# A change to a kernel

A Trainium2 kernel in Tile. Each change is traced through the code before it is run; then its result is given, and at the end why.

## The inputs

From the reference program:

~~~python
D_MODEL = 2048
BATCH = 1
SEQ = 512
DEPTH = 1
CTX_LEN = 256
GRID_W = 64
HEAD_DIM = 128
DA_HEADS = 8
DA_HALF = HEAD_DIM // 2
MLA_HEADS = 8
MLA_NOPE = 128
MLA_ROPE = 64
MLA_V = 128
Q_RANK = 384
KV_RANK = 256
ROPE_DIM = 64
ROPE_BASE = 10000.0
D_FF = 5632
CONV_W = 3
N_MOD = 6
EPS = 1e-6
Q_BLOCK = 128
DA_WIDTH = DA_HEADS * HEAD_DIM
MLA_WIDTH = MLA_HEADS * MLA_V
MIX_WIDTH = DA_WIDTH + MLA_WIDTH
MLA_QK = MLA_NOPE + MLA_ROPE
IN_WIDTH = 3 * DA_WIDTH + Q_RANK + KV_RANK + MLA_ROPE
DA_SCALE = 1.0 / math.sqrt(DA_HALF)
MLA_SCALE = 1.0 / math.sqrt(MLA_QK)
kernel_name = "hybrid_diffattn_mla_convffn_dit_layer"
_drawn_inputs = setup_inputs
def setup_inputs(seed: int = 0) -> dict:
    key = jax.random.key(seed)
    ks = jax.random.split(key, 24)
    f32 = jnp.float32
    def nrm(k, shape, fan_in, gain=1.0):
        return (gain * fan_in ** -0.5) * jax.random.normal(k, shape, f32)
    def gain(k, shape):
        return 1.0 + 0.05 * jax.random.normal(k, shape, f32)
    L = DEPTH
    return {
        "x": jax.random.normal(ks[0], (BATCH, SEQ, D_MODEL), f32),
        "c": jax.random.normal(ks[1], (BATCH, D_MODEL), f32),
        "ctx": jax.random.normal(ks[2], (BATCH, CTX_LEN, D_MODEL), f32),
        "c_ctx": jax.random.normal(ks[3], (D_MODEL,), f32),
        "w_ada": nrm(ks[4], (L, D_MODEL, N_MOD * D_MODEL), D_MODEL, 0.5),
        "b_ada": 0.02 * jax.random.normal(ks[5], (L, N_MOD * D_MODEL), f32),
        "norm1_w": gain(ks[6], (L, D_MODEL)),
        "w_in": nrm(ks[7], (L, D_MODEL, IN_WIDTH), D_MODEL),
        "q_norm_w": gain(ks[8], (L, Q_RANK)),
        "kv_norm_w": gain(ks[9], (L, KV_RANK)),
        "w_uq": nrm(ks[10], (L, Q_RANK, MLA_HEADS * MLA_QK), Q_RANK),
        "w_ukv": nrm(ks[11], (L, KV_RANK, MLA_HEADS * (MLA_NOPE + MLA_V)), KV_RANK),
        "lambda_q1": 0.1 * jax.random.normal(ks[12], (L, DA_HALF), f32),
        "lambda_k1": 0.1 * jax.random.normal(ks[13], (L, DA_HALF), f32),
        "lambda_q2": 0.1 * jax.random.normal(ks[14], (L, DA_HALF), f32),
        "lambda_k2": 0.1 * jax.random.normal(ks[15], (L, DA_HALF), f32),
        "subln_w": gain(ks[16], (L, HEAD_DIM)),
        "w_o": nrm(ks[17], (L, MIX_WIDTH, D_MODEL), MIX_WIDTH),
        "norm2_w": gain(ks[18], (L, D_MODEL)),
        "w_up": nrm(ks[19], (L, D_MODEL, 2 * D_FF), D_MODEL),
        "conv_w": nrm(ks[20], (L, CONV_W, D_FF), CONV_W),
        "conv_b": 0.02 * jax.random.normal(ks[21], (L, D_FF), f32),
        "w_down": nrm(ks[22], (L, D_FF, D_MODEL), D_FF),
        "final_w": gain(ks[23], (D_MODEL,)),
    }
def setup_inputs(seed=0):
    import zlib
    import numpy as np
    out = dict(_drawn_inputs(seed))
    spreads = {}
    factors = {'norm1_w': 8.0,
     'q_norm_w': 8.0,
     'kv_norm_w': 8.0,
     'w_uq': 3.329,
     'lambda_q1': 7.862,
     'lambda_k1': 3.184,
     'lambda_q2': 64.0,
     'lambda_k2': 7.039,
     'subln_w': 6.104,
     'norm2_w': 3.615,
     'conv_b': 8.0}
    for name, (base, spread) in spreads.items():
        noise = np.random.default_rng([zlib.crc32(name.encode()), seed]).standard_normal(out[name].shape)
        drawn = base * np.exp(spread * noise) if base else spread * noise
        out[name] = __import__('jax').numpy.asarray(drawn.astype(out[name].dtype))
    for name, factor in factors.items():
        out[name] = (out[name] * factor).astype(out[name].dtype)
    return out
~~~

## The kernel

This version passes the check below. Parts that the changes do not touch are left out, as marked.

~~~python
import math
from contextlib import ExitStack
import concourse.bass as bass
import concourse.tile as tile
from concourse import mybir
from concourse.masks import make_identity
from concourse._compat import with_exitstack
F32 = mybir.dt.float32
F32R = mybir.dt.float32r
BF16 = mybir.dt.bfloat16
AF = mybir.ActivationFunctionType
ALU = mybir.AluOpType
AX = mybir.AxisListType
PSUM = bass.MemoryType.PSUM
P = 128
D = 2048
KT = D // P
T = 512
C = 256
TT = T + C
GRID_W = 64
# ... lines 22 to 29 left out
NKEY = TT // P
NQT = T // P
FC = 4
# ... lines 33 to 44 left out
def layer_kernel(ctx: ExitStack, tc: tile.TileContext, small, rope, c_row, cc_row, x_t, ctx_t, ada, ada_k,
                 w_g0, w_f, w_v, w_uqn, w_uqr, w_ukv, w_o, w_up0, w_up, w_dn, out_t):
    nc = tc.nc
    pe, ve, sc, gp = nc.tensor, nc.vector, nc.scalar, nc.gpsimd
    cst = ctx.enter_context(tc.tile_pool(name="cst", bufs=1))
    dram = ctx.enter_context(tc.tile_pool(name="dram", bufs=1, space=bass.MemoryType.DRAM))
# ... lines 51 to 53 left out
    def nm(s):
        n[0] += 1
        return f"{s}{n[0]}"
# ... lines 57 to 61 left out
    def split(dst_h, dst_l, src, scale=None):
        if scale is None:
            sc.copy(dst_h, src)
            ve.tensor_tensor(dst_l, src, dst_h.bitcast(F32), op=ALU.subtract)
        else:
            sc.mul(dst_h, src, scale)
            ve.scalar_tensor_tensor(out=dst_l, in0=src, scalar=scale, in1=dst_h.bitcast(F32),
                                    op0=ALU.mult, op1=ALU.subtract)
    def wraw(src, cols=1024):
        raw = wrp.tile([P, 1024], F32, tag="wr", name=nm("wr"))
        nc.sync.dma_start(raw[:, :cols], src)
        return raw
    def wblock(src, cols=1024):
        raw = wraw(src, cols)
        hi = wp.tile([P, 1024], F32R, tag="wh", name=nm("wh"), bufs=3)
        lo = wp.tile([P, 1024], F32R, tag="wl", name=nm("wl"), bufs=3)
        split(hi[:, :cols], lo[:, :cols], raw[:, :cols])
        return hi, lo
    def split_tiles(pool, tags, shape, bufs, src, scale=None):
        hl = [pool.tile(shape, F32R, tag=g, name=nm(g), bufs=bufs) for g in tags]
        split(hl[0], hl[1], src, scale)
        return hl
    def mm3(out, st, mv, start, stop, skip=False):
        kw = {"skip_group_check": True} if skip else {}
# ... lines 86 to 89 left out
    sm.tile([P, 64], F32, name="edge")
# ... lines 91 to 101 left out
    ones32 = cst.tile([P, P], F32, name="ones32")
    ve.memset(ones32, 1.0)
    epst = cst.tile([P, 1], F32, name="epst")
    ve.memset(epst, EPS)
    modx = cst.tile([P, 96], F32, name="modx")
    modc = cst.tile([P, 16], F32, name="modc")
    a1 = cst.tile([P, 2 * KT], F32, name="a1")
    b1 = cst.tile([P, KT], F32, name="b1")
    a2 = cst.tile([P, KT], F32, name="a2")
    neglam = cst.tile([P, 1], F32, name="neglam")
    subs = cst.tile([P, 1], F32, name="subs")
    silu_c = dram.tile([1, D], F32, name="silu_c")
    q0_d = dram.tile([2, P, T], F32, name="q0_d")
    cq_d = [dram.tile([2, P, T], F32, name=f"cq_d{i}") for i in range(3)]
    ckv_d = [dram.tile([2, P, TT], F32, name=f"ckv_d{i}") for i in range(2)]
    x1_d = [dram.tile([P, T], F32, name=f"x1_d{i}") for i in range(KT)]
# ... lines 118 to 124 stand in the diff
        ve.stream_shuffle(t2, ps, mask=[i ^ 16 for i in range(32)])
        ve.tensor_tensor(t2, t2, ropet[:, 1, :], op=ALU.mult)
        ve.tensor_tensor(out, out, t2, op=ALU.add)
    def exp_ln_tables():
        tc.keep_in_program_order(sc.preload_act_table_set("natural_log_exp_and_others"))
    def rstd(out, ssq, dim, t1, t2):
        sc.activation(out, ssq, AF.Ln, bias=epst, scale=1.0 / dim)
        sc.activation(out, out, AF.Exp, scale=-0.5)
        ve.tensor_scalar(out=t1, in0=ssq, scalar1=1.0 / dim, scalar2=EPS, op0=ALU.mult, op1=ALU.add)
        ve.scalar_tensor_tensor(out=t2, in0=out, scalar=-0.5, in1=out, op0=ALU.mult, op1=ALU.mult)
        ve.tensor_tensor(t2, t2, t1, op=ALU.mult)
        ve.scalar_tensor_tensor(out=out, in0=t2, scalar=1.5, in1=out, op0=ALU.add, op1=ALU.mult)
    def gemv(pool, j, srcs, bufs=2, queue=None):
        w = pool.tile([P, D], F32, tag="ada", name=nm("ada"), bufs=bufs)
        (queue or nc.sync).dma_start(w, ada[j])
        for i, (vec, dst) in enumerate(srcs):
            junk = w if i == len(srcs) - 1 else pool.tile([P, D], BF16, tag="junk", name=nm("junk"), bufs=1)
            ve.tensor_tensor_reduce(out=junk, in0=w, in1=vec, op0=ALU.mult, op1=ALU.add, scale=1.0,
# ... lines 143 to 147 left out
    def c2k(dt=F32):
        return hcp.tile([P, 512], dt, tag="c2k", name=nm("c2k"))
    wp = ctx.enter_context(tc.tile_pool(name="wp", bufs=3, reuse_waits="tile"))
    wrp = tc.alloc_tile_pool(name="wrp", bufs=2, reuse_waits="tile")
    cbp = tc.alloc_tile_pool(name="cbp", bufs=1)
    cb = cbp.tile([P, D], F32, name="cb")
    sp_ = tc.alloc_tile_pool(name="sp", bufs=1, reuse_waits="tile")
    ccb = sp_.tile([P, D], F32, name="ccb")
    st = tc.alloc_tile_pool(name="st", bufs=1, side="right", reuse_waits="tile")
    KA, NU = 8, KT // 2
    KB = ((4, 5, 6, 7, 0, 1, 2, 3), tuple(range(8)))
    wsrc = ([w_f[0, hf] for hf in range(2)] + [w_v[0, kb] for kb in KB[0]]
            + [w_f[f, hf] for f in (*range(1, 7), 14, 15, 16) for hf in range(2)]
            + [w_v[1, kb] for kb in KB[1]] + [w_f[7 + h, hf] for h in range(7) for hf in range(2)])
# ... lines 162 to 169 left out
    def low(i):
        ve.tensor_tensor(hl_w[i][1], raw_w.pop(i), hl_w[i][0].bitcast(F32), op=ALU.subtract)
# ... lines 172 to 178 left out
    hx, hc, xs, cs, g0w, rows = [], [], [], [], [], {}
# ... lines 180 to 186 left out
    tables = "natural_log_exp_and_others"
    def high(hl, t, b=None):
        if b is None:
            sc.copy(hl[0], t)
        else:
            sc.activation(hl[0], t, AF.Identity, bias=b)
    def rest(hl, t, b=None):
        if b is None:
            ve.tensor_tensor(hl[1], t, hl[0].bitcast(F32), op=ALU.subtract)
        else:
            ve.scalar_tensor_tensor(out=hl[1], in0=t, scalar=b, in1=hl[0].bitcast(F32), op0=ALU.add, op1=ALU.subtract)
    row_order = [*range(KA, KT), *range(KA)]
    due = [(kt, i) for kt in row_order for i in range(2)]
    def row_load(kt):
        rows[kt] = sp_.tile([P, D], F32, tag="ada", name=nm("ada"), bufs=2)
        gp.dma_start(rows[kt], ada[kt])
    def row_sums(count, upto=None):
        while due and (count > 0 or upto is not None and row_order.index(due[0][0]) <= row_order.index(upto)):
            kt, i = due.pop(0)
            count -= 1
            w = rows[kt]
            vec, m = ((cb, modx), (ccb, modc))[i]
            out = w if i else sp_.tile([P, D], BF16, tag="junk", name=nm("junk"), bufs=1)
            ve.tensor_tensor_reduce(out=out, in0=w, in1=vec, op0=ALU.mult, op1=ALU.add, scale=1.0,
                                    scalar=col("b_ada", kt), accum_out=m[:, kt:kt + 1])
            n_ = row_order.index(kt) + 2
            if i and n_ < KT:
                row_load(row_order[n_])
    with tc.manual_schedule(engines=every):
        cpad = st.tile([P, KT, 32], F32, name="cpad")
        gp.memset(cpad, 0.0)
        for kt in range(KT):
            xs.append(a2k())
            nc.sync.dma_start(xs[kt], x_t[kt])
        wks = {}
        def scale_load(u):
            wks[u] = []
            for j in range(8):
                wk = st.tile([P, 2, 2 * P], F32, tag="adak", name=nm("adak"), bufs=9)
                nc.sync.dma_start(wk, ada_k[u, j // 4][:, (j % 4) * 2:(j % 4) * 2 + 2])
                wks[u].append(wk)
        def scale_products(u):
            a_ = acc[:, (u % 2) * 256:(u % 2) * 256 + 256]
            for j in range(4):
                for c in range(4):
                    pe.matmul(a_[32 * c:32 * c + 32], cpad[:, 4 * j + c], wks[u][2 * j + c // 2][:, c % 2],
                              start=j == 0, stop=j == 3)
        def scale_row(u):
            row = st.tile([P, 2 * P], F32, tag="row", name=nm("row"), bufs=1)
            sc.copy(row, acc[:, (u % 2) * 256:(u % 2) * 256 + 256])
            return row
        def scale_turn(u, row):
            a_ = acc[:, (u % 2) * 256:(u % 2) * 256 + 256]
            for i in range(2):
                pe.matmul(a_[:, 2 * i:2 * i + 2], row[:, i * P:(i + 1) * P], sel, start=True, stop=True)
        def scale_out(u):
            a_ = acc[:, (u % 2) * 256:(u % 2) * 256 + 256]
            for i in range(2):
                kt = 2 * u + i
                ve.tensor_scalar(out=a1[:, 2 * kt:2 * kt + 2], in0=a_[:, 2 * i:2 * i + 2], scalar1=b1[:, kt:kt + 1],
# ... lines 247 to 256 stand in the diff
            ve.tensor_tensor(sel, sel, ident[:, j:j + 2], op=ALU.add)
        ve.tensor_scalar(out=b1, in0=smt[:, OFF["b_ada"] + 16:OFF["b_ada"] + 32], scalar1=1.0, scalar2=None,
                         op0=ALU.add)
        for i in range(2):
            o = OFF["lam"] + 128 * i
            ve.tensor_tensor_reduce(out=lt, in0=smt[:, o:o + 64], in1=smt[:, o + 64:o + 128], op0=ALU.mult,
                                    op1=ALU.add, scale=1.0, scalar=0.0, accum_out=ls[:, i:i + 1])
        g0b = [b_tile() for _ in range(4)]
        acc = g0b[3]
        g0s = [s_tile(), s_tile()]
        lat0 = [g0s[0][:, :512], g0s[0][:, 512:], g0s[1][:, :512], g0s[1][:, 512:], g0b[0]]
        ctx0 = [g0b[1][:, :C], g0b[1][:, C:], g0b[2][:, :C], g0b[2][:, C:]]
        tmp = [sp_.tile([P, D], F32, tag="ada", name=nm("tmp"), bufs=2) for _ in range(2)]
        spare = sp_.tile([P, 1024], F32, tag="junk", name="spare", bufs=1)
        rinv = [st.tile([P, n_], F32, name=f"rinv{n_}") for n_ in (T, C)]
        def sum_square(i, j, x):
            s = tmp[i][:, :512]
            if j == 0:
                sc.square(s, x)
                return
            if i:
                sq = (spare[:, :512], tmp[0][:, 1536:])[j % 2]
# ... lines 279 to 304 stand in the diff
            if kt % 2 == 0:
                chl[kt // 2] = c2k(F32R), c2k(F32R)
            o = (kt % 2) * C
            hx.append((a2k(F32R), a2k(F32R)))
            hc.append(tuple(t[:, o:o + C] for t in chl[kt // 2]))
            hs[kt] = st.tile([P, TT], F32, tag="h", name=nm("h"), bufs=3)
        def parts(kt, i):
            c, hl, m = ((slice(0, T), hx[kt], modx), (slice(T, TT), hc[kt], modc))[i]
            return hl, hs[kt][:, c], m[:, kt:kt + 1] if kt >= KA else None
        def scaled(kt, i):
            x = cs[kt // 2][:, (kt % 2) * C:(kt % 2 + 1) * C] if i else xs[kt]
            ve.scalar_tensor_tensor(out=parts(kt, i)[1], in0=x, scalar=a1[:, 2 * kt + i:2 * kt + i + 1], in1=rinv[i],
                                    op0=ALU.mult, op1=ALU.mult)
        def g0_high(raw):
            g0w.append([wp.tile([P, 1024], F32R, tag=g, name=nm(g), bufs=3) for g in ("wh", "wl")])
# ... lines 320 to 328 stand in the diff
                if 1 in which and f < 4:
                    mm3(ctx0[f], w, hc[kt], kt == 0 and f % 2 == 0, kt == KT - 1, skip=True)
        for kt in range(2):
            tokens(kt)
            scaled(kt, 0)
        for kt in range(2):
            g0_high(raws_[kt])
            high(*parts(kt, 0))
# ... lines 337 to 363 stand in the diff
                tokens(kt)
                for i in range(2):
                    scaled(kt, i)
            for kt, raw in zip(pair, raws_):
                if kt >= KA:
                    row_sums(0, kt)
                for i in range(2):
                    high(*parts(kt, i))
                    rest(*parts(kt, i))
# ... lines 373 to 412 stand in the diff
    kv = tc.alloc_tile_pool(name="kv", bufs=1, side="right", reuse_waits="tile")
    kvs = tc.alloc_tile_pool(name="kvs", bufs=2, side="right", reuse_waits="tile")
    gv = iter([64 + i for i in range(16)] + [32 + i for i in range(16)] + [48 + i for i in range(16)]
              + [80 + i for i in range(16)])
    def next_gemv(pool, count, queue=None):
        for _ in range(count):
            j = next(gv, None)
            if j is not None:
                gemv(pool, j, [(cb, modx)], queue=queue)
    def gemvs(count):
        return lambda: next_gemv(sp_, count, gp)
    def rtmp(dt=F32):
        return kv.tile([P, T], dt, tag="rt", name=nm("rt"), bufs=2)
    def raw_tile(s, dt=F32):
        return kv.tile([P, TT], dt, tag="lt", name=nm(s), bufs=5)
    def raw_query(dt=F32):
        return kv.tile([P, T], dt, tag="rq", name=nm("rq"), bufs=1)
    def pair_tiles():
        return [kvs.tile([P, TT], F32R, tag=g, name=nm(g)) for g in ("kh", "kl")]
# ... lines 432 to 434 left out
    def keys(dst, lat, co, between=None):
        k = rtmp()
        hl = pair_tiles()
        sc.copy(hl[0][:, T:], co)
        apply_rope(k, lat, rtmp)
        sc.copy(hl[0][:, :T], k)
        ve.tensor_tensor(hl[1][:, T:], co, hl[0][:, T:].bitcast(F32), op=ALU.subtract)
        if between:
            between()
        ve.tensor_tensor(hl[1][:, :T], k, hl[0][:, :T].bitcast(F32), op=ALU.subtract)
        put(dst, hl)
    def stacked_queries(pool, q, scale, bufs=2):
        if pool is kvs:
            qs = [t[:, :T] for t in pair_tiles()]
        else:
            qs = [pool.tile([P, T], F32R, tag=f"qs{i}", name=nm("qs"), bufs=bufs) for i in range(2)]
        for i, (r, o) in enumerate(((lo, hi), (hi, lo))):
# ... lines 452 to 462 left out
    raws, nrm, ac = {}, {}, []
    def with_bias(f):
        t = raws[f]
        for c, i in ((slice(0, T), 0), (slice(T, TT), 1)):
# ... lines 467 to 469 left out
    def kept_keys(dst, f, between=None):
        t = with_bias(f)
        keys(dst, t[:, :T], t[:, T:], between)
    def first_query():
        q = rtmp()
        apply_rope(q, with_bias(4), rtmp)
        put(q0_d, stacked_queries(kvs, q, DA_SCALE))
    def squares(name, ts, tmps):
        nrm[name] = ts, tmps
        for t, q in zip(ts, tmps):
            sc.square(q, t)
    def square_sums(name, s):
        ts, tmps = nrm[name]
        n_ = tmps[0].shape[1]
        for i, q in enumerate(tmps):
            for c0, c1 in ((0, T), (T, n_)):
                if c1 > c0:
                    pe.matmul(s[:, c0:c1], ones32, q[:, c0:c1], start=i == 0, stop=i == len(tmps) - 1)
        nrm[name] = ts, tmps[0], s[:, :n_]
    def norm_root(name, dim):
        ts, r, s = nrm[name]
        n_ = r.shape[1]
        for c0, c1 in ((0, T), (T, n_)):
            if c1 > c0:
                rstd(r[:, c0:c1], s[:, c0:c1], dim, rtmp()[:, :c1 - c0], rtmp()[:, :c1 - c0])
    def norm_out(name, wname, i, dst):
        ts, r, s = nrm[name]
        t = ts[i]
        ve.scalar_tensor_tensor(out=t, in0=t, scalar=col(wname, i), in1=r, op0=ALU.mult, op1=ALU.mult)
# ... lines 499 to 516 stand in the diff
        wh, wl = hl_w.pop(len(steps))
        groups = [order] if type(order) is tuple else [(i,) for i in order]
        for g in groups:
            for j in range(8):
                kt = hf * 8 + j
                w = (wh[:, j * P:(j + 1) * P], wl[:, j * P:(j + 1) * P])
                if 0 in g:
                    mm3(lat, w, hx[kt], kt == 0, kt == KT - 1)
                if 1 in g and co is not None:
                    mm3(co, w, hc[kt], kt == 0, kt == KT - 1)
    def value_block(half, vo, n_, last):
        wh, wl = hl_w.pop(len(steps))
        order = [(j, t) for t in last for j in range(2)] if n_ == 7 else [(j, t) for j in range(2) for t in range(NKEY)]
        for j, t in order:
            kt = KB[half][n_] * 2 + j
            w = (wh[:, j * 512:(j + 1) * 512], wl[:, j * 512:(j + 1) * 512])
            src, o = (hx[kt], t * P) if t < 4 else (hc[kt], (t - 4) * P)
            mm3(vo[t], (src[0][:, o:o + P], src[1][:, o:o + P]), w, n_ == 0 and j == 0, n_ == 7 and j == 1)
    def step(block, *tasks):
        i = len(steps)
        block()
        cast(i + 2)
        for k, task in enumerate(tasks or [lambda: None]):
            task()
            if k == 0:
# ... lines 542 to 547 stand in the diff
            raws["b"] = t[:, :KA * 32].rearrange("p (k i) -> p k i", i=32), t[:, 256:768], t[:, 768:1024]
            gp.memset(raws["b"][0], 0.0)
# ... lines 550 to 573 stand in the diff
    def bias_turn():
        for row, a in zip(raws["b"][1:], ac):
            for i in range(row.shape[1] // P):
                pe.matmul(a[:, 2 * i:2 * i + 2], row[:, i * P:(i + 1) * P], sel, start=True, stop=True)
    def bias_out():
        for n_, c in enumerate((8, 4)):
            ve.tensor_copy(beta[:, 8 * n_:8 * n_ + c], ac[n_][:, :c])
    with tc.manual_schedule(engines=every):
        raws[4] = keep(lat0[4], None, raw_query())
# ... lines 583 to 603 stand in the diff
                fs[f] = b_tile(), (b_tile() if f == 1 else s_tile())[:, :C]
            half_feature(fs[f], hf)
        def latent(i, hf):
            if hf == 0:
                fs["q", i] = b_tile(), None
            half_feature(fs["q", i], hf)
        def feature_keys(f, between=None):
            return lambda: keys(k_d[f + 2] if f < 6 else kr_d, *fs[f], between)
        def block(f, hf, *more):
            def emit():
                feature(f, hf)
# ... lines 615 to 630 stand in the diff
        step(block(4, 1), bias_out, lambda: kept_keys(k_d[0], 2, gemvs(1)))
        step(block(5, 0), feature_keys(4), first_query)
        def ckv_squares():
            squares("ckv", [with_bias(i) for i in range(2)], [raw_tile("nq") for _ in range(2)])
        step(block(5, 1), lambda: kept_keys(k_d[1], 3, gemvs(1)))
        step(block(6, 0), feature_keys(5, gemvs(1)), ckv_squares)
        square_sums("ckv", s_tile())
        step(block(6, 1), lambda: kept_keys(k_d[2], 5), lambda: norm_root("ckv", KVR))
        cqs = []
        def keep_cq(i):
            cqs.append(keep(*fs["q", i])[:, :T])
        step(lambda: latent(0, 0), *[lambda i=i: norm_out("ckv", "kvn", i, ckv_d) for i in range(2)])
        step(lambda: latent(0, 1), feature_keys(6))
        step(lambda: latent(1, 0), gemvs(1), lambda: keep_cq(0), gemvs(1))
        step(lambda: latent(1, 1), gemvs(1))
        step(lambda: latent(2, 0), gemvs(1), lambda: keep_cq(1))
        step(lambda: latent(2, 1), gemvs(1))
        s0, s1 = s_tile(), s_tile()
        v1 = [b_tile(), s0[:, :512], s0[:, 512:], s1[:, :512], s1[:, 512:], b_tile()]
        def cq_squares():
            keep_cq(2)
            squares("cq", cqs, [raw_tile("nq")[:, :T], raw_tile("nq")[:, :T], rtmp()])
        final = (1, 2, 3, 4, 0, 5)
        def values(n_):
            return lambda: value_block(1, v1, n_, final)
        step(values(0), gemvs(1), cq_squares, gemvs(1))
        step(values(1), gemvs(1))
        square_sums("cq", b_tile())
        step(values(2), gemvs(1), lambda: norm_root("cq", QR), gemvs(1))
        step(values(3), *[lambda i=i: norm_out("cq", "qn", i, cq_d) for i in range(3)], gemvs(1))
        step(values(4), gemvs(1), gemvs(1))
        step(values(5), gemvs(1), gemvs(1))
        step(values(6), gemvs(1), gemvs(1))
        sp_.release()
# ... lines 665 to 673 left out
        klz = [dk.tile([P, 2, TT], F32R, name=nm("klz")) for _ in range(2)]
        def da_keys(h):
            ks = dk.tile([P, 2, TT], F32R, tag="ks", name=nm("ks"), bufs=2)
# ... lines 677 to 690 left out
        for t, hl in zip(final, staged):
            put_value(1, v1, t, hl)
        wready.extend(hl_w.pop(NBLK + i) for i in range(2))
        raw_w["next"] = NBLK + 2
    ve.tensor_tensor(neglam, ls[:, 1:2], ls[:, 0:1], op=ALU.subtract)
    ve.tensor_scalar(out=neglam, in0=neglam, scalar1=-LAMBDA_INIT, scalar2=None, op0=ALU.add)
    ve.tensor_scalar(out=subs, in0=col("sub"), scalar1=1.0 - LAMBDA_INIT, scalar2=None, op0=ALU.mult)
    kvs.release()
# ... lines 699 to 702 left out
    def scores_softmax(mms, pool, tag, bufs, l):
        s = s_tile()
        for c0, c1 in ((0, T), (T, TT)):
            for i, (a, b) in enumerate(mms):
                pe.matmul(s[:, c0:c1], a, b[:, c0:c1], start=i == 0, stop=i == len(mms) - 1)
        m = sm.tile([P, 1], F32, tag="m", name=nm("m"), bufs=4)
        ve.tensor_reduce(out=m, in_=s[:, :TT], axis=AX.X, op=ALU.max, negate=True)
        p = pool.tile([P, TT], F32, tag=tag, name=nm(tag), bufs=bufs)
        sc.activation(p, s[:, :TT], AF.Exp, bias=m, accum_out=l)
        return p
    def weighted_values(pool, ws, v, dst, last=False):
        po = b_tile("po", 1)
        for kt in range(NKEY):
# ... lines 716 to 719 left out
            mm3(po, v(kt), (wth, wtl), kt == 0, kt == NKEY - 1)
# ... lines 721 to 724 left out
    def da_queries(h):
# ... lines 726 to 728 left out
        for hf in range(2):
            wh, wl = next_block()
            for j in range(8):
                w = (wh[:, j * P:(j + 1) * P], wl[:, j * P:(j + 1) * P])
                mm3(lat, w, hx[hf * 8 + j], hf + j == 0, hf * 8 + j == KT - 1)
        ahead(2)
        q = da_rtmp()
        apply_rope(q, lat, da_rtmp)
        return stacked_queries(dk, q, DA_SCALE)
    def da_head(h, qs):
# ... lines 739 to 745 stand in the diff
            l = sm.tile([P, 2], F32, tag="l", name=nm("l"), bufs=4)
            ps = [scores_softmax([(qs[i][:, c], ks[:, i]), (qs[i][:, c], kl[:, i])], da, f"p{i}", (8, 3)[i],
                                 l[:, i:i + 1]) for i in range(2)]
            rl = sm.tile([P, 2], F32, tag="rl", name=nm("rl"), bufs=4)
            ve.reciprocal(rl, l)
            gp.tensor_scalar(out=ps[1], in0=ps[1], scalar1=rl[:, 1:2], scalar2=neglam, op0=ALU.mult, op1=ALU.mult)
            ve.scalar_tensor_tensor(out=ps[0], in0=ps[0], scalar=rl[:, 0:1], in1=ps[1], op0=ALU.mult, op1=ALU.add)
            ws.append(ps[0])
        weighted_values(da, ws, lambda kt: (v[:, 0, kt], v[:, 1, kt]), o)
# ... lines 755 to 759 left out
    def latents(src, width):
        hl = [mc.tile([P, width], F32R, name=nm("cn")) for _ in range(2)]
# ... lines 762 to 765 left out
    ckvn = [latents(d, TT) for d in ckv_d]
    ma = tc.alloc_tile_pool(name="ma", bufs=1, side="right", reuse_waits="tile")
    def latent_pair(pr):
# ... lines 769 to 779 left out
        def queries_keys(i):
# ... lines 781 to 784 left out
            qn.append(split_tiles(ma, ("qnh", "qnl"), [P, T], 2, po, MLA_SCALE))
            t = [ma.tile([P, TT], F32R, tag=g, name=nm(g), bufs=2) for g in ("knh", "knl")]
            for c0, c1 in ((0, T), (T, TT)):
# ... lines 788 to 791 left out
                split(t[0][:, c0:c1], t[1][:, c0:c1], po)
# ... lines 793 to 817 left out
        q, rs, t2 = (mb.tile([P, T], F32, tag=g, name=nm(g), bufs=1) for g in ("sq", "sr", "s2"))
# ... lines 819 to 822 left out
        pe.matmul(po, ones32, q, start=True, stop=True)
        rstd(rs, po, P, mb.tile([P, T], F32, tag="sq", name=nm("s1"), bufs=1), t2)
        ve.scalar_tensor_tensor(out=oraw[h], in0=oraw[h], scalar=subs, in1=rs, op0=ALU.mult, op1=ALU.mult)
# ... lines 826 to 855 left out
    wo = tc.alloc_tile_pool(name="wo", bufs=1, reuse_waits="tile")
    cb = wo.tile([P, D], F32, name="cb2")
    nc.sync.dma_start(cb, silu_c.to_broadcast([P, D]))
    osp = []
    for h in range(16):
        hl = a2k(F32R), q2k(F32R)
        split(hl[0], hl[1], oraw[h])
        osp.append(hl)
    def add_square(pool, ss, x, first):
        if first:
            sc.square(ss, x)
        else:
            q = pool.tile([P, T], F32, tag="sq", name=nm("sq"), bufs=2)[:, :x.shape[1]]
            sc.square(q, x)
            gp.tensor_tensor(out=ss, in0=ss, in1=q, op=ALU.add)
    def token_norm(pool, ss, last):
        n = ss.shape[1]
        po = b_tile()[:, :n]
        pe.matmul(po, ones32, ss, start=True, stop=False)
        for i, x in enumerate(last):
            q = pool.tile([P, T], F32, tag="h", name=nm("sq"), bufs=5)[:, :n]
            sc.square(q, x)
            pe.matmul(po, ones32, q, start=False, stop=i == len(last) - 1)
        r = pool.tile([P, T], F32, tag="nr", name=nm("nr"), bufs=1)[:, :n]
        t1, t2 = (pool.tile([P, T], F32, tag="h", name=nm("n"), bufs=5)[:, :n] for _ in range(2))
        rstd(r, po, D, t1, t2)
        return r
    x1, ss = [], wo.tile([P, T], F32, name="ss")
    for g in range(4):
        if g % 2:
            outs = [b_tile() for _ in range(4)]
        else:
# ... lines 888 to 894 stand in the diff
            for j, i in sorted(order, key=lambda t: t[1]) if kb == 7 else order:
                kt, o = kb * 2 + j, j * 512 + i * P
                mm3(outs[i], (wh[:, o:o + P], wl[:, o:o + P]), osp[kt], kt == 0, kt == 15)
        for i in range(4):
            dt = g * 4 + i
            xr = wo.tile([P, T], F32, tag="xr", name=nm("xr"), bufs=3)
            nc.sync.dma_start(xr, x_t[dt])
            x = b2k()
            ve.scalar_tensor_tensor(out=x, in0=outs[i], scalar=modx[:, 32 + dt:33 + dt], in1=xr,
                                    op0=ALU.mult, op1=ALU.add)
            x1.append(x)
            gp.dma_start(x1_d[dt], x)
            if g < 3:
                add_square(wo, ss, x, dt == 0)
    for dt in range(KT):
        ve.scalar_tensor_tensor(out=a2[:, dt:dt + 1], in0=modx[:, 64 + dt:65 + dt], scalar=1.0,
                                in1=col("n2", dt), op0=ALU.add, op1=ALU.mult)
    db = sm.tile([P, 8], F32, name="db")
    ve.tensor_tensor(db, modx[:, 56:64], modx[:, 48:56], op=ALU.add)
# ... lines 914 to 919 left out
    hp = tc.alloc_tile_pool(name="hp", bufs=1, side="right", reuse_waits="tile")
    h0, h1 = slice(0, HT), slice(HT, T)
    r = token_norm(hp, ss, x1[12:])
    def half(t):
        return t[:, h0], t[:, h1]
    hf, hx, t1, t2, t3, t4 = ([None] * KT for _ in range(6))
    def normed(kt):
        b = modx[:, 48 + kt:49 + kt]
        h = hf[kt] = hp.tile([P, T], F32, tag="h", name=nm("h"), bufs=5)
        ve.scalar_tensor_tensor(out=h, in0=x1[kt], scalar=a2[:, kt:kt + 1], in1=r, op0=ALU.mult, op1=ALU.mult)
        hx[kt] = (a2k(F32R), q2k(F32R) if kt >= 8 else hp.tile([P, T], F32R, tag="h12", name=nm("h12"), bufs=8))
        for t, c in zip(hx[kt], (h0, h1)):
            hh, hl = half(t)
            sc.activation(hh, h[:, c], AF.Identity, bias=b)
            ve.scalar_tensor_tensor(out=hl, in0=h[:, c], scalar=b, in1=hh.bitcast(F32), op0=ALU.add, op1=ALU.subtract)
    spare = [tp.tile([P, T], F32R, tag="tp", name=nm("tp")) for _ in range(8)]
    def sums(j):
        a, c, b = hf[j], hf[j + 8], modx[:, 56 + j:57 + j]
        d1, d2 = (hp.tile([P, HT], F32, tag="d", name=nm("d"), bufs=2) for _ in range(2))
        def put_away(t, src):
            t[j] = q2k(F32R) if t is t1 else spare.pop(0) if spare else b2k(F32R)
            split(*half(t[j]), src)
        ve.scalar_tensor_tensor(out=d1, in0=c[:, h1], scalar=db[:, j:j + 1], in1=a[:, h1], op0=ALU.add, op1=ALU.add)
        ve.scalar_tensor_tensor(out=d2, in0=d1, scalar=modx[:, 48 + j:49 + j], in1=a[:, h0], op0=ALU.subtract,
                                op1=ALU.subtract)
# ... lines 945 to 947 left out
        ve.scalar_tensor_tensor(out=d1, in0=c[:, h0], scalar=b, in1=d2, op0=ALU.add, op1=ALU.subtract)
# ... lines 949 to 956 left out
        for n_, kb in enumerate(order):
# ... lines 958 to 974 left out
        sc.activation(t, g, AF.Identity, scale=col("cw", NFT + ft), bias=col("cb", ft))
# ... lines 976 to 978 left out
        ve.scalar_tensor_tensor(out=t[:, 1:], in0=g[:, :T - 1], scalar=col("cw", ft), in1=t[:, 1:],
                                op0=ALU.mult, op1=ALU.add)
        ve.scalar_tensor_tensor(out=t[:, :T - 1], in0=g[:, 1:], scalar=col("cw", 2 * NFT + ft), in1=t[:, :T - 1],
                                op0=ALU.mult, op1=ALU.add)
# ... lines 983 to 987 left out
        ve.tensor_tensor(t, t, u, op=ALU.mult)
        hl = [ff.tile([P, T], F32R, tag=g_, name=nm(g_), bufs=5) for g_ in ("ah", "al")]
# ... lines 990 to 992 left out
        ve.tensor_tensor(hl[1], t, hl[0].bitcast(F32), op=ALU.subtract)
# ... lines 994 to 1019 left out
    for ft in PAIRS:
        for k in range(7):
            jobs.append(("p", ft, k))
            c, n_ = ft // FC, (ft % FC) * 7 + k
# ... lines 1024 to 1040 left out
    with tc.manual_schedule(engines={mybir.EngineType.PE, mybir.EngineType.Activation, mybir.EngineType.DVE,
# ... lines 1042 to 1217 left out
        def block(dp, th, fs):
            if fs[0] == 0:
                po[dp, th] = b_tile(*next(banks[th]))
            t = po[dp, th]
            for i in range(2):
                for f in fs:
                    o = (f % 2) * 256 + i * P
                    mm3(t[:, HS[i]], [w[:, o:o + P] for w in ew[dp][f // 2]],
                        [a[:, HS[th]] for a in acts[NFT - FC + f]], i == 0 and f == 0, f == FC - 1, skip=True)
# ... lines 1227 to 1232 left out
        ss, late = {}, {0: [], 1: []}
# ... lines 1234 to 1319 left out
def _rope_tables(np):
    rows = T // GRID_W
    inv = np.float32(10000.0) ** (-np.arange(16, dtype=np.float32) / np.float32(16))
    row = np.repeat(np.arange(rows), GRID_W).astype(np.float32)
# ... lines 1324 to 1330 left out
def _layout(np, i):
    c = np.ascontiguousarray
    cols = lambda v: v.reshape(-1, P).T
# ... lines 1334 to 1387 left out
~~~

## The check

Each version is built for the chip and then run in the instruction-level simulator with its race detector on. The run must end, and the outputs must be finite and agree with the reference within bounds. A version can fail by a data race, a semaphore race, a deadlock, NaN or inf, wrong values, a read of memory that it has not written, or a refusal by the build. The simulator fills memory that was never written with NaN and refuses most reads of bytes that still belong to an earlier tile. Tile gives a tile its slot at its first write; tiles of one tag take their slots in the order in which the code first writes them, while other ready work may be reordered; a deadlock over slots is found when the kernel is built. The race detector takes semaphore waits and drains, with what follows from them, as order. Queue order serves between TensorE's matmuls and transposes, except in the row-tile case below; on another engine it does not order a compute instruction's write after an earlier compute instruction's read, whatever the distance. It also counts as data races, when nothing orders them, two engines on one PSUM bank and 32-partition quadrant, reads included; two matmuls from different row tiles of one tiling mode into one bank and quadrant; and two Pool instructions in which different Q7 cores both read or both write the same 16 partitions, the cores being counted from each operand's start partition. A wait on an engine's compute instruction covers its earlier compute instructions. Most reads of SBUF or PSUM bytes last written under another tensor's name are refused, padding included.

## Change 1, to the kernel above

~~~diff
--- before.py
+++ after.py
@@ -118,7 +118,7 @@
     o_d = [dram.tile([P, T], F32, name=f"o_d{h}") for h in range(NH)]
     kr_d = dram.tile([2, P, TT], F32, name="kr_d")
     k_d = [dram.tile([2, P, TT], F32, name=f"k_d{h}") for h in range(NH)]
-    v_d = [dram.tile([4, P, 2, NKEY, P], F32, name=f"v_d{i}") for i in range(2)]
+    v_d = [dram.tile([2, NKEY, P, 512], F32, name=f"v_d{i}") for i in range(2)]
     def apply_rope(out, ps, tmp):
         t2 = tmp()
         ve.tensor_tensor(out, ps, ropet[:, 0, :], op=ALU.mult)
@@ -247,10 +247,11 @@
                                  scalar2=col("n1", kt), op0=ALU.add, op1=ALU.mult)
         scale_load(0)
         raws_ = [wraw(w_g0[kt], 640) for kt in range(2)]
-        for i in range(8):
-            cs.append(c2k())
-            nc.sync.dma_start(cs[i], ctx_t[i])
-        scale_load(1)
+        def ctx_load(n_):
+            for i in n_:
+                cs.append(c2k())
+                nc.sync.dma_start(cs[i], ctx_t[i])
+        ctx_load(range(4))
         sc.activation(cpad[:, :, 0:2], smt[:, OFF["cc"]:OFF["cc"] + 2 * KT].rearrange("p (k i) -> p k i", i=2), AF.Silu)
         ve.tensor_tensor(sel, ident[:, 0:2], ident[:, 32:34], op=ALU.add)
         for j in (64, 96):
@@ -279,26 +280,34 @@
             else:
                 sq = wp.tile([P, 1024], F32, tag=("wh", "wl")[j % 2], name=nm("sq"), bufs=3)[:, :512]
             sc.square(sq, x)
-            if j < (15, 7)[i]:
-                ve.tensor_tensor(s, s, sq, op=ALU.add)
+            if i == 0 and j > 11:
+                pe.matmul(g0b[1], ones32, sq, start=j == 12, stop=False)
+                if j == KT - 1:
+                    pe.matmul(g0b[1], ones32, s, start=False, stop=True)
                 return
-            if i:
-                ts = [(t[:, c], ctx0[2]) for t in (s, sq) for c in (slice(0, C), slice(C, 2 * C))]
-            else:
-                ts = [(s, g0b[1]), (sq, g0b[1])]
-            for n_, (t, out) in enumerate(ts):
-                pe.matmul(out, ones32, t, start=n_ == 0, stop=n_ == len(ts) - 1)
+            ve.tensor_tensor(s, s, sq, op=ALU.add)
+        def ctx_sum():
+            for h_ in range(2):
+                pe.matmul(ctx0[2], ones32, tmp[1][:, h_ * C:(h_ + 1) * C], start=h_ == 0, stop=h_ == 1)
+        def keep_warm(count, cols):
+            for _ in range(count):
+                pe.matmul(lat0[0][:, :cols], ones32, cpad.rearrange("p k i -> p (k i)")[:, :cols], start=True, stop=True)
         def root(i):
             n_ = (T, C)[i]
             rstd(rinv[i], (g0b[1], ctx0[2])[i], D, tmp[i][:, 512:512 + n_], tmp[i][:, 1024:1024 + n_])
+        keep_warm(7, 512)
         for kt in range(KT):
             sum_square(0, kt, xs[kt])
         sc.preload_act_table_set(tables)
+        scale_products(0)
+        scale_load(1)
+        ctx_load(range(4, 8))
+        keep_warm(2, 256)
         root(0)
-        scale_products(0)
         row = scale_row(0)
         scale_turn(0, row)
         scale_out(0)
+        keep_warm(8, 256)
         sc.activation(ls, ls, AF.Exp)
         hs, chl = {}, {}
         def tokens(kt):
@@ -320,9 +329,9 @@
             sc.copy(g0w[-1][0][:, :640], raw[:, :640])
         def g0_low(kt, raw):
             ve.tensor_tensor(g0w[kt][1][:, :640], raw[:, :640], g0w[kt][0][:, :640].bitcast(F32), op=ALU.subtract)
-        def g0_mm(kt, which):
+        def g0_mm(kt, which, fs=(4, 0, 1, 2, 3)):
             wh, wl = g0w[kt]
-            for f in (4, 0, 1, 2, 3):
+            for f in fs:
                 w = (wh[:, f * P:(f + 1) * P], wl[:, f * P:(f + 1) * P])
                 if 0 in which:
                     mm3(lat0[f], w, hx[kt], kt == 0, kt == KT - 1)
@@ -337,27 +346,60 @@
             g0_low(kt, raws_[kt])
             rest(*parts(kt, 0))
         raws_ = [wraw(w_g0[kt], 640) for kt in (2, 3)]
+        g0_mm(0, (0,))
+        scale_products(1)
+        scale_load(2)
         nc.sync.dma_start(cb, c_row.to_broadcast([P, D]))
         nc.sync.dma_start(ccb, cc_row.to_broadcast([P, D]))
-        g0_mm(0, (0,))
-        g0_mm(1, (0,))
-        for i in range(8):
+        for i in range(4):
             sum_square(1, i, cs[i])
+        row = scale_row(1)
+        g0_mm(1, (0,), (4, 0))
+        scale_turn(1, row)
+        g0_mm(1, (0,), (1, 2, 3))
+        for kt in (2, 3):
+            tokens(kt)
+        for i in range(4, 6):
+            sum_square(1, i, cs[i])
+        scale_out(1)
+        scaled(2, 0)
+        for i in range(6, 8):
+            sum_square(1, i, cs[i])
+        g0_high(raws_[0])
+        high(*parts(2, 0))
+        g0_low(2, raws_[0])
+        rest(*parts(2, 0))
+        ctx_sum()
         root(1)
+        g0_mm(2, (0,))
+        scale_products(2)
         for kt in range(2):
             scaled(kt, 1)
         for kt in range(2):
             high(*parts(kt, 1))
             rest(*parts(kt, 1))
-        scale_products(1)
-        row = scale_row(1)
         g0_mm(0, (1,))
-        scale_turn(1, row)
-        scale_out(1)
         g0_mm(1, (1,))
+        row = scale_row(2)
+        scale_turn(2, row)
+        g0_high(raws_[1])
+        scaled(3, 0)
+        high(*parts(3, 0))
+        g0_low(3, raws_[1])
+        rest(*parts(3, 0))
+        scale_out(2)
+        for kt in (2, 3):
+            scaled(kt, 1)
+        for kt in (2, 3):
+            high(*parts(kt, 1))
+            rest(*parts(kt, 1))
+        for wide in (cb, ccb):
+            sc.activation(wide, wide, AF.Silu)
+        sc.preload_act_table_set(tables)
         gp.tensor_copy(gate, ccb[:, 0:1])
         for kt in row_order[:2]:
             row_load(kt)
+        gp.dma_start(silu_c, cb[0:1])
         def next_tokens(u):
             pair = (2 * u + 2, 2 * u + 3)
             for kt in pair:
@@ -373,40 +415,32 @@
                 hs.pop(kt)
                 g0_high(raw)
                 g0_low(kt, raw)
-        for u in range(NU):
+        for u in range(1, NU):
             if u + 2 < NU:
                 scale_load(u + 2)
-            if u == 0:
+            if u == 1:
                 nc.sync.dma_start(ropet, rope)
-            elif u + 1 < NU:
+            if u + 1 < NU:
                 raws_ = [wraw(w_g0[kt], 640) for kt in (2 * u + 2, 2 * u + 3)]
-            if u:
-                g0_mm(2 * u, (0, 1))
+            g0_mm(2 * u, (0, 1) if u > 1 else (1,))
             if u + 2 < NU:
                 scale_products(u + 2)
-            if u:
-                g0_mm(2 * u + 1, (0, 1))
+            g0_mm(2 * u + 1, (0, 1))
             if u + 1 < NU:
                 next_tokens(u)
             if u + 2 < NU:
                 row = scale_row(u + 2)
                 scale_turn(u + 2, row)
-            if u == 0:
-                for wide in (cb, ccb):
-                    sc.activation(wide, wide, AF.Silu)
-                sc.preload_act_table_set(tables)
-                gp.dma_start(silu_c, cb[0:1])
-            elif u < NU - 1:
-                row_sums(3)
+            if u < NU - 1:
+                row_sums(3 if u < 5 else 2)
             else:
                 for i in range(2):
                     load(i)
                 for i in range(2):
                     cast(i)
-                    row_sums(2)
                     low(i)
                     load(i + 2)
-                row_sums(1)
+                    row_sums(2)
             if u + 2 < NU:
                 scale_out(u + 2)
     st.release()
@@ -499,18 +533,26 @@
         hl = [g[:, :r.shape[1]] for g in pair_tiles()]
         split(hl[0], hl[1], t)
         put(dst[i], hl)
-    def add_shift(kts):
+    def add_shift(kts, between=None):
+        late = []
         for kt in kts:
-            for hl, m, n_ in ((hx[kt], modx, T), (hc[kt], modc, C)):
-                t = rtmp()[:, :n_]
-                ve.tensor_tensor(t, hl[0].bitcast(F32), hl[1].bitcast(F32), op=ALU.add)
-                high(hl, t, m[:, kt:kt + 1])
-                rest(hl, t, m[:, kt:kt + 1])
+            t = kvs.tile([P, TT], F32, tag="kh", name=nm("sh"))
+            for hl, m, c in ((hx[kt], modx, slice(0, T)), (hc[kt], modc, slice(T, TT))):
+                ve.tensor_tensor(t[:, c], hl[0].bitcast(F32), hl[1].bitcast(F32), op=ALU.add)
+                high(hl, t[:, c], m[:, kt:kt + 1])
+                late.append((hl, t[:, c], m[:, kt:kt + 1]))
+            if len(late) > 2:
+                for _ in range(2):
+                    rest(*late.pop(0))
+        if between:
+            between()
+        for p in late:
+            rest(*p)
     def put_value(half, vo, t, hl=None):
-        hl = [g[:, :512].rearrange("p (h d) -> p h d", h=4) for g in hl or pair_tiles()]
-        split(hl[0], hl[1], vo[t].rearrange("p (h d) -> p h d", h=4))
+        hl = [g[:, :512] for g in hl or pair_tiles()]
+        split(hl[0], hl[1], vo[t])
         for i, g in enumerate(hl):
-            nc.sync.dma_start(v_d[half][:, :, i, t].rearrange("h p d -> p h d"), g.bitcast(F32))
+            nc.sync.dma_start(v_d[half][i, t], g.bitcast(F32))
     steps = []
     def half_feature(out, hf, order=(0, 1)):
         lat, co = out
@@ -542,6 +584,14 @@
                 low(i + 2)
                 load(i + 4)
         steps.append(i)
+    bw = {}
+    def bias_load(n_):
+        bw[n_] = sp_.tile([P, D], F32, tag="ada", name=nm("bw"), bufs=2)
+        if n_ == 3:
+            gp.dma_start(bw[n_][:, :1024], w_f[0, 0])
+        else:
+            for i, kt in enumerate(range(3 * n_, min(3 * n_ + 3, KA))):
+                gp.dma_start(bw[n_][:, i * 640:(i + 1) * 640], w_g0[kt])
     def bias_products(n_):
         if n_ == 0:
             t = sp_.tile([P, 1024], F32, tag="junk", name=nm("bias"), bufs=1)
@@ -550,24 +600,17 @@
             for i, m in enumerate((modx, modc)):
                 ve.tensor_copy(raws["b"][0][:, :, i], m[:, :KA])
             ac.extend(b_tile() for _ in range(2))
-        spad = raws["b"][0]
-        w = sp_.tile([P, D], F32, tag="ada", name=nm("bw"), bufs=2)
-        if n_ < 3:
-            kts = range(3 * n_, min(3 * n_ + 3, KA))
-            for i, kt in enumerate(kts):
-                gp.dma_start(w[:, i * 640:(i + 1) * 640], w_g0[kt])
-            for i, kt in enumerate(kts):
-                r = slice(32 * (kt % 4), 32 * (kt % 4) + 32)
-                o = i * 640
-                pe.matmul(ac[0][r], spad[:, kt], w[:, o:o + 512], start=kt < 4, stop=kt >= KA - 4)
-                pe.matmul(ac[1][r, :P], spad[:, kt], w[:, o + 512:o + 640], start=kt < 4, stop=kt >= KA - 4,
+        spad, w = raws["b"][0], bw[n_]
+        for i, kt in enumerate(range(3 * n_, min(3 * n_ + 3, KA)) if n_ < 3 else range(KA)):
+            r = slice(32 * (kt % 4), 32 * (kt % 4) + 32)
+            edge = {"start": kt < 4, "stop": kt >= KA - 4}
+            if n_ == 3:
+                pe.matmul(ac[1][r, P:2 * P], spad[:, kt], w[:, kt * P:(kt + 1) * P], start=False, stop=kt >= KA - 4,
                           skip_group_check=True)
-            return
-        gp.dma_start(w[:, :1024], w_f[0, 0])
-        for kt in range(KA):
-            r = slice(32 * (kt % 4), 32 * (kt % 4) + 32)
-            pe.matmul(ac[1][r, P:2 * P], spad[:, kt], w[:, kt * P:(kt + 1) * P], start=False, stop=kt >= KA - 4,
-                      skip_group_check=True)
+                continue
+            o = i * 640
+            pe.matmul(ac[0][r], spad[:, kt], w[:, o:o + 512], **edge)
+            pe.matmul(ac[1][r, :P], spad[:, kt], w[:, o + 512:o + 640], skip_group_check=True, **edge)
     def bias_rows():
         for row, a in zip(raws["b"][1:], ac):
             sc.copy(row, a[:, :row.shape[1]])
@@ -583,21 +626,23 @@
         for f in (2, 3, 0, 1):
             raws[f] = keep(lat0[f], ctx0[f])
         e = b_tile(), s_tile()[:, :C]
-        step(lambda: half_feature(e, 0, [0, 1]), lambda: row_sums(2))
+        step(lambda: half_feature(e, 0, [0, 1]), lambda: row_sums(2), lambda: row_sums(1))
         step(lambda: half_feature(e, 1, [1, 0]), lambda: row_sums(2), lambda: row_sums(1))
         raws[5] = keep(*e)
         s0, s1 = s_tile(), s_tile()
         v0 = [b_tile(), s0[:, :512], s0[:, 512:], s1[:, :512], s1[:, 512:], b_tile()]
         first = (0, 5, 1, 2, 3, 4)
-        plan = ([lambda: row_sums(2), lambda: row_sums(1), lambda: add_shift([0])],
-                [lambda: row_sums(1), lambda: add_shift([1, 2])],
-                [lambda: add_shift([3, 4, 5])],
-                [lambda: add_shift([6, 7]), gemvs(1)],
-                [gemvs(1), gemvs(1)], [gemvs(1), gemvs(1)], [gemvs(1), gemvs(1)], [gemvs(1), gemvs(1)])
+        plan = ([lambda: row_sums(2), lambda: row_sums(1)],
+                [lambda: add_shift([0], lambda: row_sums(2))],
+                [lambda: add_shift([1], lambda: row_sums(2))],
+                [lambda: add_shift([2, 3, 4])],
+                [lambda: add_shift([5, 6], gemvs(1))],
+                [lambda: add_shift([7], gemvs(1)), gemvs(1)],
+                [gemvs(1), gemvs(1)], [gemvs(1), gemvs(1)])
         for n_ in range(8):
             step(lambda: value_block(0, v0, n_, first), *plan[n_])
-        def lay(ts):
-            return [lambda t=t: put_value(0, v0, t) for t in ts]
+        def lay(t, own=False):
+            return lambda: put_value(0, v0, t, [rtmp(F32R), rtmp(F32R)] if own else None)
         fs = {}
         def feature(f, hf):
             if hf == 0:
@@ -615,16 +660,19 @@
                 for m in more:
                     m()
             return emit
-        a, b, c, d, e_, f_ = lay(first)
-        step(block(1, 0), a, b, gemvs(1), c)
-        step(block(1, 1), d, gemvs(1), e_, f_, gemvs(1))
-        step(block(2, 0), feature_keys(1, gemvs(1)))
+        step(block(1, 0), lay(0), lay(5), gemvs(1), lay(1, True))
+        step(block(1, 1), lay(2), lay(3), gemvs(1), lay(4, True))
+        bias_load(0)
+        step(block(2, 0), gemvs(1), feature_keys(1))
         bias_products(0)
+        bias_load(1)
         step(block(2, 1), gemvs(1), gemvs(1))
         bias_products(1)
+        bias_load(2)
         step(block(3, 0), feature_keys(2, gemvs(1)))
         bias_products(2)
-        step(block(3, 1), gemvs(1))
+        bias_load(3)
+        step(block(3, 1), gemvs(1), gemvs(1))
         bias_products(3)
         bias_rows()
         step(block(4, 0, bias_turn), feature_keys(3, gemvs(1)))
@@ -739,7 +787,9 @@
         ks, kl = da_keys(h) if h else keys0
         v = da.tile([P, 2, NKEY, P], F32R, tag="v", name=nm("v"), bufs=2)
         o = da.tile([P, T], F32, tag="o", name=nm("o"), bufs=2)
-        nc.sync.dma_start(v.bitcast(F32), v_d[h // 4][h % 4])
+        for i in range(2):
+            nc.sync.dma_start(v[:, i].bitcast(F32),
+                              v_d[h // 4][i][:, :, h % 4 * P:(h % 4 + 1) * P].rearrange("t p d -> p t d"))
         ws = []
         for qt in range(NQT):
             c = slice(qt * P, (qt + 1) * P)
@@ -888,7 +938,7 @@
             s0, s1 = s_tile(), s_tile()
             outs = [s0[:, :512], s0[:, 512:], s1[:, :512], s1[:, 512:]]
         for kb in range(8):
-            if kb != 7 if g else kb > 2:
+            if kb != 7 if g else kb:
                 next_gemv(wo, 1)
             wh, wl = wblock(w_o[g, kb])
             order = [(j, i) for j in range(2) for i in range(4)]
~~~

### Trace

1. Hunks in order.
 - `v_d` becomes `[2, NKEY, P, 512]`.
 - `ctx_t` loads are split 4+4, and `scale_load(1)` moves later.
 - `sum_square` sums j=12..15 on TensorE. `ctx_sum` and `keep_warm` are new.
 - `g0_mm` gets `fs`.
 - The prologue now absorbs trip u=0: tags `h`, `wh/wl`, `wr`, `adak`, `row`, `ada`, and the bank of `acc`.
 - The loop starts at u=1, with new `row_sums` counts.
 - `add_shift` uses `kvs` tag `kh` and late `rest`.
 - `put_value` writes flat rows.
 - `bias_load` is split from `bias_products`.
 - Step tasks are reshuffled, the `v` load is cut in two, and `wo` runs more gemvs.

2. Value layout. Writer: `nc.sync.dma_start(v_d[half][i, t], g.bitcast(F32))`, 128x512. Reader: `v_d[h // 4][i][:, :, h % 4 * P:(h % 4 + 1) * P].rearrange("t p d -> p t d")`, giving [128,6,128] into `v[:, i]`, also [128,6,128]. For h=5: half 1, columns 128..255, which is head 1 of that half. Element (p,t,d) is token t*128+p in both. The two loads i=0,1 fill all of `v`. The SBUF side keeps partitions in dim 0, as the Trainium skill's DMA page demands. Layouts agree.

3. Sum of squares, i=0. j=0 squares into `s`; j=1..11 add; j=12 matmuls `sq` with start=True; 13, 14 and 15 accumulate; at 15 `s` goes in with stop=True. All 16 terms enter once. `sq` rotates over `wh`/`wl` with 3 slots, and its readers come earlier in the code than each reuse. For i=1, j=1..7 all add to `s`, and `ctx_sum` adds the halves 0:256 and 256:512 into `ctx0[2]`, two kt per `cs` tile. Correct, and `root(1)` follows `ctx_sum`.

4. `keep_warm` writes `lat0[0][:, :cols]` with ones32 and the 512 columns of `cpad`. Who wrote `cpad`? The memset covers all of it and Silu covers columns 0:2, both before. 512 fp32 is one bank. Does the junk survive? `g0_mm(0, (0,))` starts `lat0[0]` with kt==0, and by the PSUM page a first matmul clears the bank's bits and overwrites. All are TensorE writes over K=128, so no different row tiles. Nothing reads the junk.

5. `acc` halves share one bank. Order: products(0), row(0), turn(0), out(0); products(1), row(1), turn(1), out(1); products(2), row(2), turn(2), out(2). Each group of products closes before another start lands in the bank. Is products(2) against the DVE read of out(1) a collision? out(1) stands earlier in the code, and Tile serialises two engines on a bank. a1 for kt 2,3 is ready before `scaled(2, 0)`, and for kt 4,5 before `next_tokens(1)`.

6. `adak` has 9 slots, 8 per u. `scale_load(1)` follows products(0), `scale_load(2)` follows products(1), and in u=1 `scale_load(3)` follows products(2). For these `adak` slots the sync queue waits only for earlier PE work. `wr` has 2 slots: raws 2,3 load after `g0_low(0/1)`, and raws 4,5 after `g0_low(2/3)`.

7. Tag `h` has 3 slots, but tokens(0..3) create four. First writes: hs[0], hs[1], hs[2] by `scaled(2, 0)`, then hs[3] by `scaled(3, 0)`. Does hs[0] end first? `rest(*parts(0, 1))` stands before `scaled(3, 0)` on the same engine, so yes. `wh/wl`: g0w[3] is first written after `g0_mm(0, (1,))`, the last reader of g0w[0]; g0w[4] follows `g0_mm(1, (1,))`; g0w[5] follows `g0_mm(2, (1,))`. The slot counts behind `c2k` and `a2k` are left out, but `chl` is still first written after the eight `cs`, and each `hx` after its `scaled`.

8. Coverage of `g0_mm`: kt=0 and 1 get (0,) and then (1,), kt=1's first split into (4,0) and (1,2,3). kt=2 gets (0,) in the prologue and (1,) at u=1. kt=3 gets (0,1). u=7 runs 14 and 15 with stop. No kt is lost or doubled.

9. Row sums, 32 due. u=1..4: 12; u=5: 14; in u=6 `next_tokens` forces kt 15, giving 16, then 18; u=7 adds 2 in each of two trips: 22. The `e` steps add 3+3: 28; plan[0]: 31; plan[1]: 32. `add_shift([0])` needs 18 and `[1]` needs 20. `[2,3,4]` comes when all are done. `cb` and `ccb` are Silu'd before any of this. The `ada` slots of `tmp` and the `junk` slot of `spare` end at `root(1)` and the last `sum_square(1, 7)`, both earlier.

10. `add_shift` against `value_block(0)`: n_=4 uses kt 0,1, n_=5 uses 2,3, n_=7 uses 6,7. Shifts land in steps 1, 2, 3, 4 and 5 (kt 7), each ahead of its block. The first `e` half, which wants unshifted kt 0..7, ran before. `kh` has two slots; in `[2,3,4]` the third tile is written after both rests of the first. `late` is drained at the end, so every low part is written.

11. Bias: `bw0` holds kt 0..2 (1920 of 2048 columns), `bw1` 3..5, `bw2` 6,7, `bw3` 1024 columns. Flags as before: start kt<4 per quadrant, the second range start=False onto bits already cleared. Suspicion: `ada` has 2 slots, and while `bw1` is held two gemvs run. The first takes the other slot and ends in its DVE reduce; the second can take that slot again, since slots come from a free pool. Were it to wait for `bw1` instead, products(1) would need only earlier loads and `spad`; whether the build would take that order cannot be read here. `bw3` with two gemvs is the same case.

12. Gemv count before `sp_.release()`: plan 7; (1,0)..(4,0) bring 16; (4,1), (5,1), (6,0): 19; latents: 24; values: 36. `wo`: 7 per g, 28. Sum 64, the list's length. Entries 16..19 (columns 32..35) precede g=0's output. The old count was 38+26, so none is dropped.

13. `put_value` with `rtmp(F32R)`: [128,512], two slots of `rt`, all 512 columns written by `split` and read by the DMA. Order 0,5,1,2,3,4 is unchanged, and all lays precede `block(2, 0)`, which needs their PSUM slots.

14. Weighing: no wrong index, count or flag appears. The riskiest new access is the second gemv tile in `ada` while `bw1` is held, closed by the free pool and the first gemv's earlier reduce; next is hs[3], closed by `rest(*parts(0, 1))` ahead of it. The forecast is a pass, with a residue for slot deadlock.

Verdict before the run: it passes the check (chance of passing: 82 in 100).

### Result

The version passed the check. It also gave the right result on a Trainium2 chip.

## Why change 1 passed

A near version read memory that it had not written, or went out of bounds:

~~~text
RuntimeError: Attempt to read data for sbuf tensor modx_89 (id: 11) accessed memory that's uninitialized
~~~

From that version to this one:

~~~diff
--- before.py
+++ after.py
@@ -939,5 +939,5 @@
             outs = [s0[:, :512], s0[:, 512:], s1[:, :512], s1[:, 512:]]
         for kb in range(8):
-            if kb != 7 if g else kb > 2:
+            if kb != 7 if g else kb:
                 next_gemv(wo, 1)
             wh, wl = wblock(w_o[g, kb])
~~~

The easiest place to break was the number of `next_gemv` turns. Each takes one entry of `gv`, which lists 64 columns of `modx` (64..79, 32..47, 48..63, 80..95). Nothing printed checks that all are taken.

The change moves work out of the steps before `sp_.release()`. There the passing kernel took 38 entries: 9 in the old `plan`, 9 in blocks (1, 0) to (4, 0), 20 later. This version takes 36: 7, 9 and 20. The `wo` loop must supply 28. With `if kb != 7 if g else kb:` group 0 gives 7 (`kb` 1..7) and groups 1 to 3 give 7 each, so 36 + 28 = 64.

The near version kept `kb > 2`: group 0 gave 5, so 36 + 26 = 62. The last two entries, columns 94 and 95, were never written. Its message names `modx_89` as read while "uninitialized", which fits. The reading line is likely among those left out, since every printed read of `modx` stops at column 79. In the passing kernel `kb > 2` was enough because 38 + 26 = 64.

The deciding rule is the check's: a version can fail by a read of memory that it has not written. The message shows it at work.

The trace in hindsight. The forecast was right. Step 12 decided it: "values: 36", 28 in `wo`, "Sum 64, the list's length", and the old "38+26" all recount. It names the very sum that the near version missed by two. A harmless detail of step 9 is off: `spare` is last used at `sum_square(1, 6)`, because an odd `j` takes `tmp[0]`; that use too comes before the row loads.

The pass settles step 11's open doubt for the build: a second `gemv` tile in tag `ada` while `bw1` or `bw3` is held makes no slot deadlock. Step 11 rested on a guess about the free pool, and step 7 on the left-out slot counts of `c2k` and `a2k`; the build took both. Step 14 ranked the `ada` slots as riskiest, whereas the near run shows the count in step 12 was the tight place.

To carry over. When a change moves tasks that each draw from one shared iterator with a silent default, as `next(gv, None)` does, recount every draw across all phases against the list's length. A shortfall leaves the last columns unwritten.
